# A change to a kernel

A Trainium2 kernel in raw Bass. Each change is traced through the code before it is run; then its result is given, and at the end why.

## The inputs

From the reference program:

~~~python
D_MODEL = 1024
BATCH = 1
SEQ = 512
DEPTH = 2
CTX_LEN = 256
GRID_W = 64
N_EVEN = (DEPTH + 1) // 2
N_ODD = DEPTH // 2
N_MOD = 6
EPS = 1e-6
MIX_WIDTH = D_MODEL
FOURIER_WIDTH = MIX_WIDTH // 2
FOURIER_GROUPS = 4
FOURIER_GROUP_DIM = FOURIER_WIDTH // FOURIER_GROUPS
GLA_HEADS = 4
GLA_VAL_WIDTH = MIX_WIDTH - FOURIER_WIDTH
GLA_DV = GLA_VAL_WIDTH // GLA_HEADS
GLA_DK = GLA_DV // 2
GLA_KEY_WIDTH = GLA_HEADS * GLA_DK
GLA_GATE_RANK = 16
GLA_GATE_TEMP = 16.0
GLA_CHUNK = 64
EVEN_SPLITS = [FOURIER_WIDTH,
               FOURIER_WIDTH + GLA_KEY_WIDTH,
               FOURIER_WIDTH + 2 * GLA_KEY_WIDTH,
               FOURIER_WIDTH + 2 * GLA_KEY_WIDTH + GLA_VAL_WIDTH,
               FOURIER_WIDTH + 2 * GLA_KEY_WIDTH + 2 * GLA_VAL_WIDTH]
EVEN_IN_WIDTH = EVEN_SPLITS[-1] + GLA_GATE_RANK
HEAD_DIM = 128
ATT_HEADS = D_MODEL // HEAD_DIM
ATT_KV_HEADS = 2
ATT_GROUP = ATT_HEADS // ATT_KV_HEADS
Q_WIDTH = ATT_HEADS * HEAD_DIM
Q_BLOCK = 128
CONV_W = 3
def setup_inputs(seed=0):
    out = dict(first_inputs(seed))
    for name, value in second_inputs(seed + 1).items():
        if name != "x":
            out[name + "_2"] = value
    return out
def setup_inputs(seed=0):
    import zlib
    import numpy as np
    out = dict(_drawn_inputs(seed))
    spreads = {}
    factors = {'g_gla_out': 2.735,
     'g_q': 7.678,
     'g_k': 8.0,
     'rw_lnx_g_2': 3.693,
     'rw_lnx_b_2': 5.011,
     'hg_lb_logits_2': 2.741,
     'hg_norm_g_2': 3.788}
    for name, (base, spread) in spreads.items():
        noise = np.random.default_rng([zlib.crc32(name.encode()), seed]).standard_normal(out[name].shape)
        drawn = base * np.exp(spread * noise) if base else spread * noise
        out[name] = jnp.asarray(drawn.astype(out[name].dtype))
    for name, factor in factors.items():
        out[name] = (out[name] * factor).astype(out[name].dtype)
    return out
~~~

## The kernel

This version passes the check below. Parts that the changes do not touch are left out, as marked.

~~~python
from contextlib import ExitStack
from math import exp
import concourse.bass as bass
from concourse import mybir
F32 = mybir.dt.float32
I32 = mybir.dt.int32
ALU = mybir.AluOpType
ACT = mybir.ActivationFunctionType
AX = mybir.AxisListType
MUL, ADD, SUB = ALU.mult, ALU.add, ALU.subtract
P = 128
D = 1024
KD = D // P
LAT, CTX = 512, 256
T = LAT + CTX
# ... lines 16 to 19 left out
KF = DFF // P
# ... lines 21 to 23 left out
NE = 64
# ... lines 25 to 32 left out
COL = {}
# ... lines 34 to 38 left out
OFF = {}
# ... lines 40 to 42 left out
    OFF[_name] = _at
    _at += _n
BIG = _at
BIG_N = 25600
STAT_N = 5500
STAT = BIG + BIG_N
ARENA = STAT + STAT_N
def stage(nc, name, names, early=None):
    st = ExitStack()
    sems = {n: nc.alloc_semaphore(f"{name}_{n}") for n in names.split()}
    sems.update(early or {})
    st.callback(nc.all_engine_barrier)
    st.callback(lambda: nc.clear_and_free_semaphores(list(sems.values())))
    return st, sems
class Count:
    def __init__(self, eng, sem, base=0):
        self.eng, self.sem, self.base, self.n = eng, sem, base, 0
    def done(self, ins):
        ins.then_inc(self.sem, 1)
        self.n += 1
        return ins
    def wait(self):
        self.eng.wait_ge(self.sem, self.base + self.n)
    def link(self, ins):
        self.done(ins)
        self.wait()
def kernel_program(nc, io):
    top = ExitStack()
    with top:
        ar = top.enter_context(nc.sbuf_tensor("arena", [P, ARENA], F32))
        ps = top.enter_context(nc.psum_tensor("psum", [P, 8, 512], F32))
        def at(off, *dims):
            n = 1
            for d in dims:
                n *= d
            v = ar[:, off:off + n]
            if len(dims) == 2:
                v = v.rearrange("p (a b) -> p a b", a=dims[0])
            if len(dims) == 3:
                v = v.rearrange("p (a b c) -> p a b c", a=dims[0], b=dims[1])
            return v
# ... lines 84 to 93 left out
        H = m["at"](BIG, KF, T)
# ... lines 95 to 102 left out
        up = Feed(nc, "up0", io["w_ffn_up"][0], KD)
# ... lines 104 to 113 left out
        up = Feed(nc, "up1", io["w_ffn_up"][1], KD)
        project(nc, m, "ato", ato, m["A"], [LAT] * KD, residual(m, LAT, 1, 2), squares=LAT, then=up)
        down = Feed(nc, "dn1", io["w_ffn_down"][1], KF)
        ffn_up(nc, m, 1, LAT, up, Norm(m, LAT, 3, (1, 3)), down)
        rwp = Feed(nc, "rwp", io["w_in_2"][0:15], KD)
        ctx = {"ctx": nc.alloc_semaphore("ctx2")}
        project(nc, m, "dn1", down, H, [LAT] * KD, residual(m, LAT, 1, 5), squares=LAT, then=rwp,
# ... lines 121 to 123 left out
        project(nc, m, "rwp", rwp, m["A"], sizes, rwkv_in(m, sizes), norm=Norm(m, T, 4, (2, 0)))
        gates, masks = {"gw": nc.alloc_semaphore("rw_gw")}, {"mk": nc.alloc_semaphore("rw_mk")}
        rwkv_keys(nc, m, lambda sp: load_rwkv_gates(sp, m, io, {**gates, **masks}))
        rwkv_gates(nc, m, io, gates)
        rwkv_scan(nc, m, io, masks)
        hgp = Feed(nc, "hgp", io["w_in_2"][15:35], KD)
        rwkv_out(nc, m, io, hgp)
# ... lines 131 to 137 stand in the diff
        project(nc, m, "out", out, m["A"], [LAT] * KD, residual(m, LAT, 2, 2), squares=LAT,
                also=lambda sp: router_tables(sp, m, io, early))
        norm_only(nc, m, "n7", Norm(m, LAT, 5, (2, 3)))
        router(nc, m, io, early)
        experts(nc, m, io)
        final_norm(nc, m, "n8", COL["gfin_2"], io=io)
MOD_PASS = 2048
MOD_PASSES = MT * P // MOD_PASS
def modulations(nc, m, io, then):
    NS = 3
    KH = KD // 2
    NP = 3 * MOD_PASSES
    CH = 2 * NP
    st, s = stage(nc, "mod", "const x zero sc mm rows tr ev own sq ss " + " ".join(f"w{u}" for u in range(NS)))
    slots = m["at"](BIG, NS, KH, MOD_PASS)
    cols, ps, mod, gsc, ident = m["cols"], m["ps"], m["mod"], m["gsc"], m["ident"]
# ... lines 154 to 156 left out
    with st, nc.Block() as block:
        @block.sync
        def _(sp):
            sp.dma_start(cols, io["cols"]).then_inc(s["const"], 16)
            for n in range(CH):
                u = n % NS
                if n >= NS:
                    sp.wait_ge(s["mm"], n - NS + 1)
                sp.dma_start(slots[:, u, :, :].rearrange("p k n -> p (k n)"),
                             io["w_mod_r"][n * P:(n + 1) * P, :]).then_inc(s[f"w{u}"], 16)
            then.begin(m, sp)
# ... lines 168 to 183 left out
        def _(act):
            act.wait_ge(s["const"], 16)
            act.wait_ge(s["zero"], 1)
            cv = cols[:, COL["c"]:COL["c"] + 4 * KD].rearrange("p (g v k) -> p g k v", g=2, v=2)
            act.activation(silu_c[:, 0, :, 0:2], cv[:, 0, :, :], ACT.Silu)
            act.activation(silu_c[:, 1, :, 0:2], cv[:, 1, :, :], ACT.Silu).then_inc(s["sc"], 1)
            for n in range(NP):
                act.wait_ge(s["mm"], 2 * n + 2)
                if n >= 2:
                    act.wait_ge(s["tr"], n - 1)
                act.activation(rows[:, n % 2, :], ps[:, n % 2, :], ACT.Copy).then_inc(s["rows"], 1)
        @block.tensor
        def _(pe):
            def turn(n):
# ... lines 198 to 203 left out
                t.then_inc(s["tr"], 1)
            pe.wait_ge(s["sc"], 1)
# ... lines 206 to 224 left out
        def _(dve):
# ... lines 226 to 232 left out
            for n in range(NP):
                l, t = n // MOD_PASSES, n % MOD_PASSES
                dve.wait_ge(s["tr"], n + 1)
# ... lines 236 to 280 left out
class Norm:
# ... lines 282 to 285 left out
        self.rstd = m["misc"][:, RSTD:RSTD + self.tiles]
# ... lines 287 to 294 left out
    def act(self, act, s):
# ... lines 296 to 299 left out
            act.activation(self.root[:, 0:self.tiles], m["ps"][:, 6, 0:self.tiles], ACT.Sqrt, scale=1.0 / D,
                           bias=m["misc"][:, 0:1]).then_inc(s["nrt"], 1)
        for k in range(KD):
            act.wait_ge(s["nxn"], k + 1)
            for j, a, b in [(0, 0, LAT)] + ([(1, LAT, T)] if self.n == T else []):
                o = act.activation(m["A"][:, k, a:b], self.xn[:, k % 2, a:b], ACT.Identity,
                                   scale=m["gsc"][:, self.gsc, j * KD + k:j * KD + k + 1],
# ... lines 307 to 320 left out
        mm = pe.matmul(m["ps"][:, 6, t:t + 1], ss[:, t * P:(t + 1) * P], m["ones"][:, 0:1], start=True, stop=True)
# ... lines 322 to 324 left out
        mm = pe.matmul(m["ps"][:, 6 + t // 4, t % 4 * P:(t % 4 + 1) * P], rstd[:, t:t + 1].to_broadcast([P, P]), m["ident"],
                       start=True, stop=True)
    mm.then_inc(s["nbc"], 1)
def project(nc, m, name, feed, src, sizes, evac, norm=None, squares=None, then=None, also=None):
    st, s = stage(nc, name, Norm.SEMS + "mm act dve own sq ss", feed.sems)
    ps, kt, N = m["ps"], feed.kt, feed.n
# ... lines 331 to 334 left out
        def _(sp):
            feed.rest(m, sp, s["mm"])
            if also is not None:
                also(sp)
            if then is not None:
                then.behind(m, sp, feed, s["mm"])
# ... lines 341 to 396 left out
def residual(m, n, layer, which):
    def evac(t):
        def run(dve, s, b):
            for j, a, e in ([(0, 0, LAT), (1, LAT, T)] if n == T else [(0, 0, LAT)]):
                x = m["X"][:, t, a:e]
                g = m["mod"][:, layer, j, which * KD + t:which * KD + t + 1]
                ins = dve.scalar_tensor_tensor(x, m["ps"][:, 2 * b + j, 0:e - a], g, x, MUL, ADD)
# ... lines 404 to 406 left out
def ffn_up(nc, m, layer, n, feed, norm, then):
    N = 2 * KF
    st, s = stage(nc, f"up{layer}", Norm.SEMS + "mm cv tp own sl hv", feed.sems)
    ps, A, cols, at = m["ps"], m["A"], m["cols"], m["at"]
    H = at(BIG, KF, T)
# ... lines 412 to 419 left out
        def _(sp):
            feed.rest(m, sp, s["mm"])
            then.behind(m, sp, feed, s["mm"])
# ... lines 423 to 475 left out
    st, s = stage(nc, name, Norm.SEMS)
    with st, nc.Block() as block:
        @block.tensor
        def _(pe):
            norm.pe(pe, s)
        @block.scalar
        def _(act):
            norm.act(act, s)
        @block.vector
        def _(dve):
            norm.dve(dve, s)
def final_norm(nc, m, name, gain, ctx=None, io=None):
    st, s = stage(nc, name, "nsum nrt nrs nbc x sq ss cx cs y", ctx)
    X, ps, misc, at = m["X"], m["ps"], m["misc"], m["at"]
    ss, sq, root = at(NRM_SS, T), at(NRM_SQ, 2, T), at(NRM_RT, 8)
    rstd = misc[:, RSTD:RSTD + 4]
    bank = 6 if io is None else 0
    with st, nc.Block() as block:
        @block.sync
        def _(sp):
            if io is not None:
                for k in range(KD):
                    sp.wait_ge(s["x"], k + 1)
                    sp.dma_start(io["out"][k * P:(k + 1) * P, :], X[:, k, 0:LAT]).then_inc(s["y"], 16)
                sp.wait_ge(s["y"], 16 * KD)
        @block.tensor
        def _(pe):
            if io is None:
                sums_to_tokens(pe, m, s, 4)
            pe.wait_ge(s["nrs"], 1)
            roots_to_columns(pe, m, s, rstd, 4)
# ... lines 507 to 552 left out
EV_CUM = EV_Z + T
EV_TMP = EV_CUM + 4 * T
def fourier(nc, m, io):
    st, s = stage(nc, "fft", "tab g gc o oc")
    at, ps, A = m["at"], m["ps"], m["A"]
# ... lines 558 to 560 left out
    cc, sc = at(o + 8 * LAT, 2, CTX), at(o + 8 * LAT + 2 * CTX, 2, CTX)
    f = at(o + 8 * LAT + 4 * CTX, 2 * P)
    G = at(o + 8 * LAT + 4 * CTX + 2 * P, TT, 2 * P)
    with st, nc.Block() as block:
        @block.sync
        def _(sp):
            sp.dma_start(f, io["dft128"]).then_inc(s["tab"], 16)
            for dst, src in ((cl, "cos_lat"), (sl, "sin_lat"), (cc, "cos_ctx"), (sc, "sin_ctx")):
                sp.dma_start(dst, io[src].rearrange("(k p) n -> p k n", p=P)).then_inc(s["tab"], 16)
# ... lines 570 to 591 left out
        def _(act):
            for g in range(4):
                act.wait_ge(s["g"], g + 1)
                if g:
                    act.wait_ge(s["o"], g)
                act.activation(G.rearrange("p t c -> p (t c)"),
                               ps[:, 0:3, :].rearrange("p a c -> p (a c)"), ACT.Copy).then_inc(s["gc"], 1)
        @block.vector
        def _(dve):
            for g in range(4):
                b = 3 + 2 * (g % 2)
                dve.wait_ge(s["o"], g + 1)
                dve.tensor_copy(A[:, g, :], ps[:, b:b + 2, :].rearrange("p a c -> p (a c)")[:, 0:T]
                                ).then_inc(s["oc"], 1)
def gla_gates(nc, m, io):
    st, s = stage(nc, "glg", "w pre a own")
    at, ps, cols = m["at"], m["ps"], m["cols"]
    wg = at(OFF["W"], 2, 256)
    z = at(EV_Z, T)
    cum = at(EV_CUM, 4, T)
    t1, t2 = at(OFF["W"] + 512, T), at(OFF["W"] + 512 + T, T)
    with st, nc.Block() as block:
        @block.sync
        def _(sp):
            sp.dma_start(wg[0:16, :, :], io["w_gla_gate"].rearrange("d r n -> r d n")).then_inc(s["w"], 16)
        @block.tensor
        def _(pe):
            pe.wait_ge(s["w"], 16)
            for n in range(4):
                lhsT = wg[0:16, n // 2, (n % 2) * P:(n % 2 + 1) * P]
                pe.matmul(ps[:, 2 * n, :], lhsT, z[0:16, 0:LAT], start=True, stop=True)
                pe.matmul(ps[:, 2 * n + 1, 0:CTX], lhsT, z[0:16, LAT:T], start=True, stop=True).then_inc(s["pre"], 1)
        @block.scalar
        def _(act):
            a = Count(act, s["a"])
            for n in range(4):
                b = cols[:, COL["bgate"] + n:COL["bgate"] + n + 1]
                act.wait_ge(s["pre"], n + 1)
                if n:
                    act.wait_ge(s["own"], 3 * n)
                a.link(act.activation(t1, pair_banks(ps, n, T), ACT.Abs, bias=b))
                a.link(act.activation(t1, t1, ACT.Exp, scale=-1.0))
                a.link(act.activation(t1, t1, ACT.Ln, bias=m["misc"][:, 3:4]))
        @block.vector
        def _(dve):
            own = Count(dve, s["own"])
            for n in range(4):
                b = cols[:, COL["bgate"] + n:COL["bgate"] + n + 1]
                dve.wait_ge(s["a"], 3 * n + 1)
                own.link(dve.tensor_scalar(t2, pair_banks(ps, n, T), b, 0.0, ADD, ALU.min))
                dve.wait_ge(s["a"], 3 * n + 3)
                own.link(dve.tensor_tensor(t2, t2, t1, SUB))
                own.link(running_sum(dve, m["rst128"], t2, cum[:, n, :], n // 2))
def running_sum(dve, reset, src, dst, backward):
    if backward:
        return dve.tensor_tensor_scan(dst[:, ::-1], reset, src[:, ::-1], 0.0, MUL, ADD)
    return dve.tensor_tensor_scan(dst, reset, src, 0.0, MUL, ADD)
ROUNDS = [(0, 2, 1, 4, 0), (2, 4, 1, 0, 0), (6, 6, -1, 5, 1)]
HG_IN = BIG
HG_CUM = BIG + 20 * T
# ... lines 652 to 659 stand in the diff
    return m["at"](off, n, T)[:, :, bass.ds(col, w)]
def gated_scan(nc, m, name, cfg, io):
    st, s = stage(nc, name, "tab ref exps vb hat tr trc sc sm o0 o1 zs0 zs1 upd0 upd1 z0 z1 oev own init qc er fown")
    at, ps = m["at"], m["ps"]
    NP, C, sc_, NC = cfg["pairs"], cfg["C"], cfg["scale"], P // cfg["C"]
    ZW = 512 // NP
    o = cfg["base"]
    bufs = {}
    for n, w in (("mu", P), ("ml", P), ("pref", NC * NP), ("dl", NC * NP), ("nref", NC * NP), ("erl", 2 * NC * NP),
                 ("elp", NP), ("st", 8 * P if NP == 4 else 4 * P), ("ep", NP * P), ("en", NP * P)):
        bufs[n], o = o, o + w
    w0 = OFF["W"]
# ... lines 672 to 674 left out
    masks = [at(bufs["mu"], P).bitcast(I32), at(bufs["ml"], P).bitcast(I32)]
# ... lines 676 to 680 left out
    ep, en, qh, kh = (at(bufs[n], NP, P) for n in ("ep", "en", "qh", "kh"))
# ... lines 682 to 687 left out
    chunks = [list(range(NC)), list(range(NC))[::-1]]
    lastcol = [C - 1, 0]
    def rounds(e, body, before=None):
        for j, (first, count, step, t0, d) in enumerate(ROUNDS):
# ... lines 692 to 702 left out
    def after(e, sem, count):
        if not isinstance(count, int) or count:
            e.wait_ge(s[sem], count)
    with st, nc.Block() as block:
        @block.sync
        def _(sp):
            for j in range(2):
                sp.dma_start(masks[j], io["masks"][cfg["masks"][j]]).then_inc(s["tab"], 16)
            sp.dma_start(bm, io["blockmask"][:, 0:ZW] if NP == 4 else io["blockmask2"]).then_inc(s["tab"], 16)
        def pe_body(pe, n, col, d, nxt):
# ... lines 713 to 716 left out
            pe.wait_ge(s["hat"], n + 1)
            for p in range(NP):
                mm = pe.transpose(ps[:, 0, p * P:(p + 1) * P], kh[:, p, :], m["ident"])
            mm.then_inc(s["tr"], 1)
# ... lines 721 to 725 left out
            mm.then_inc(s["sc"], 1)
            pe.wait_ge(s["sm"], n + 1)
            pe.wait_ge(s["trc"], n + 1)
# ... lines 729 to 760 left out
        def act_front(act, n, col, d):
            after(act, "tr", n)
            act.activation(vb, tiles_at(m, cfg["v"], 4, col), ACT.Copy).then_inc(s["vb"], 1)
            act.wait_ge(s["ref"], n + 1)
# ... lines 765 to 767 left out
            cum = at(cfg["cum"][d], NP * T)
# ... lines 769 to 785 left out
        def dve_refs(dve, n, col, d):
            own = Count(dve, s["fown"], n)
            after(dve, "exps", n)
            cum = cfg["cum"][d]
# ... lines 790 to 806 left out
        def dve_body(dve, n, col, d, nxt):
# ... lines 808 to 832 left out
            dst = tiles_at(m, cfg["o"], 4, col)
# ... lines 834 to 841 left out
        def _(pe):
            rounds(pe, pe_body)
        @block.scalar
        def _(act):
            act_front(act, *first_round)
            rounds(act, act_body)
# ... lines 848 to 863 left out
def gla_out(nc, m, then):
    st, s = stage(nc, "glo", "sq mm rt rs sr a b fin own")
    at, ps = m["at"], m["ps"]
    O = at(OFF["A"] + 4 * T, 4, T)
# ... lines 868 to 872 left out
    ps = m["ps"]
    with st, nc.Block() as block:
        @block.sync
        def _(sp):
            then.begin(m, sp)
# ... lines 878 to 894 left out
        def _(pe):
            for h in range(heads):
                b = 2 * (h % 2)
                pe.wait_ge(s["sq"], h + 1)
                if h >= 2:
                    pe.wait_ge(s["rt"], h - 1)
                mm = pe.matmul(ps[:, b, :], ones, sq[:, h % 2, 0:LAT], start=True, stop=True)
                if n == T:
                    mm = pe.matmul(ps[:, b + 1, 0:CTX], ones, sq[:, h % 2, LAT:T], start=True, stop=True)
                mm.then_inc(s["mm"], 1)
        @block.vector
        def _(dve):
            own = Count(dve, s["own"])
            for h in range(heads):
                dve.wait_ge(s["rt"], h + 1)
                x = rs[:, h % 2, 0:n]
                own.link(dve.reciprocal(x, x))
                own.link(dve.tensor_tensor(O[:, h, 0:n], O[:, h, 0:n], x, MUL))
                dve.wait_ge(s["sr"], h + 1)
                dve.scalar_tensor_tensor(O[:, h, 0:n], O[:, h, 0:n], gain(h), r[:, h, 0:n], MUL, MUL
                                         ).then_inc(s["fin"], 1)
def qk_norm_rope(nc, m, io):
    st, s = stage(nc, "qkn", "tab sq mm rt g rot own fin vt")
    at, ps, cols = m["at"], m["ps"], m["cols"]
    qkv = at(BIG, 12, T)
    flat = at(BIG, 12 * T)
    W = OFF["W"]
# ... lines 922 to 924 left out
    def after(e, sem, count):
        if not isinstance(count, int) or count:
            e.wait_ge(s[sem], count)
    with st, nc.Block() as block:
        @block.sync
        def _(sp):
            sp.dma_start(cos, io["rope_cos"]).then_inc(s["tab"], 16)
            sp.dma_start(sin, io["rope_sin"]).then_inc(s["tab"], 16)
            sp.dma_start(perm, io["swap_halves"]).then_inc(s["tab"], 16)
# ... lines 934 to 951 left out
        def _(pe):
            pe.wait_ge(s["tab"], 16 * 3)
            for first, count, h0, off, w in segments:
                def sums(i):
                    pe.wait_ge(s["sq"], i + (first + 1))
                    after(pe, "rt", i + first)
                    pe.matmul(ps[:, 0, 0:w], m["ones"], sq[:, 0:w], start=True, stop=True).then_inc(s["mm"], 1)
# ... lines 959 to 1000 left out
def attention(nc, m, io, then):
    st, s = stage(nc, "att", "sco mx nm ex rs pn tr ptc pv oe")
    at, ps = m["at"], m["ps"]
# ... lines 1004 to 1008 left out
    sm, o = at(o, 3, 4), o + 12
    scale = float(P) ** -0.5
    N = 32
    with st, nc.Block() as block:
        @block.sync
        def _(sp):
            then.begin(m, sp)
        @block.tensor
        def _(pe):
            def scores(g):
                if g >= 2:
                    pe.wait_ge(s["ex"], g - 1)
                b = 2 * (g % 2)
                lhsT, k = qkv[:, g // 4, g % 4 * P:(g % 4 + 1) * P], qkv[:, 8 + g // 16, :]
                pe.matmul(ps[:, b, :], lhsT, k[:, 0:LAT], start=True, stop=True)
                pe.matmul(ps[:, b + 1, 0:CTX], lhsT, k[:, LAT:T], start=True, stop=True).then_inc(s["sco"], 1)
# ... lines 1025 to 1048 left out
        def _(act):
# ... lines 1050 to 1055 left out
            def done(n):
                act.wait_ge(s["pv"], 4 * n + 4)
                act.activation(m["A"][:, n, 0:LAT], ps[:, 6 + n % 2, :], ACT.Copy).then_inc(s["oe"], 1)
# ... lines 1059 to 1092 left out
RW_R, RW_K, RW_V = BIG, BIG + 4 * T, BIG + 8 * T
RW_WD, RW_AD, RW_GD = BIG + 12 * T, BIG + 13 * T, BIG + 14 * T
RW_T1, RW_KK = BIG + 15 * T, BIG + 16 * T
RW_A_HAT = (BIG + 20 * T, OFF["A"] + 4 * T)
RW_R_HAT = (BIG + 24 * T, OFF["W"])
RW_B_HAT = (BIG + 28 * T, BIG + 32 * T)
RW_K_HAT = (OFF["A"], BIG + 36 * T)
RW_BON = OFF["W"] + 4 * T
RW_LAST = RW_BON + 4 * LAT
RW_C = 64
RW_NC = T // RW_C
RW_Y = RW_KK
RW_SCRATCH = [(RW_R, 8 * T), (RW_WD, 2 * T), (RW_T1, T), (RW_Y + 4 * LAT, 4 * T - 4 * LAT)]
def rwkv_in(m, sizes):
    cols, ps = m["cols"], m["ps"]
# ... lines 1108 to 1138 left out
def rwkv_keys(nc, m, loads):
    st, s = stage(nc, "rwk", "t sq mm rt own fin")
    at, ps, cols = m["at"], m["ps"], m["cols"]
    k, kk = at(RW_K, 4, T), at(RW_KK, 4, T)
    sq, rs = at(OFF["W"], 2, T), at(OFF["W"] + 2 * T, 2, T)
    with st, nc.Block() as block:
        @block.sync
        def _(sp):
            loads(sp)
        @block.vector
        def _(dve):
            own = Count(dve, s["own"])
            for p in range(4):
                c = cols[:, COL["k_k"] + p:COL["k_k"] + p + 1]
                dve.tensor_scalar(kk[:, p, :], k[:, p, :], c, None, MUL).then_inc(s["t"], 1)
            for p in range(4):
# ... lines 1155 to 1158 left out
                dve.tensor_tensor(kk[:, p, :], kk[:, p, :], x, MUL).then_inc(s["fin"], 1)
        @block.scalar
        def _(act):
# ... lines 1162 to 1164 left out
            def square(p):
# ... lines 1166 to 1168 left out
                act.activation(sq[:, p % 2, :], kk[:, p, :], ACT.Square).then_inc(s["sq"], 1)
# ... lines 1170 to 1178 left out
        def _(pe):
            for p in range(4):
                b = 2 * (p % 2)
                pe.wait_ge(s["sq"], p + 1)
                if p >= 2:
                    pe.wait_ge(s["rt"], p - 1)
                pe.matmul(ps[:, b, :], m["bones"], sq[:, p % 2, 0:LAT], start=True, stop=True)
                pe.matmul(ps[:, b + 1, 0:CTX], m["bones"], sq[:, p % 2, LAT:T], start=True, stop=True
                          ).then_inc(s["mm"], 1)
def rwkv_gates(nc, m, io, early):
    st, s = stage(nc, "rwg", "pw pa sw sa cu ex t1 ka ea ep en own", early)
    at, ps, cols = m["at"], m["ps"], m["cols"]
    w2, a2 = rwkv_gate_weights(m)
    wd, ad = at(RW_WD, T), at(RW_AD, T)
    r, k, kk = at(RW_R, 4, T), at(RW_K, 4, T), at(RW_KK, 4, T)
    last = at(RW_LAST, 2, 4, RW_NC)
    bon = at(RW_BON, 4, LAT)
    N = 8
    def hat(which, n):
        return at(which[n % 2] + n // 2 * T, T)
    with st, nc.Block() as block:
# ... lines 1200 to 1212 left out
        def _(act):
            def gates(n):
# ... lines 1215 to 1217 left out
                act.activation(hat(RW_A_HAT, n), pair_banks(ps, 0, T), ACT.Sigmoid, bias=cols[:, c:c + 1]).then_inc(s["sw"], 1)
                act.wait_ge(s["pa"], n + 1)
                c = COL["a0"] + 4 * d + p
                act.activation(hat(RW_R_HAT, n), pair_banks(ps, 1, T), ACT.Sigmoid, bias=cols[:, c:c + 1]).then_inc(s["sa"], 1)
            def exps(n):
                d, p = n % 2, n // 2
                a, cum = hat(RW_A_HAT, n), hat(RW_K_HAT, n)
                act.wait_ge(s["ex"], n + 1)
                act.activation(a, a, ACT.Exp, scale=-TAU).then_inc(s["ea"], 1)
                ends = cum.rearrange("p (a c) -> p a c", c=RW_C)[:, :, RW_C - 1 if d == 0 else 0]
                act.activation(last[:, d, p, :], ends, ACT.Exp, scale=-TAU)
                act.wait_ge(s["t1"], n + 1)
                act.wait_ge(s["ka"], n + 1)
                act.activation(hat(RW_R_HAT, n)[:, 0:LAT], cum[:, 0:LAT], ACT.Exp, scale=-TAU).then_inc(s["ep"], 1)
                act.wait_ge(s["ep"], n + 1)
                act.activation(cum, cum, ACT.Exp, scale=TAU).then_inc(s["en"], 1)
            for n in range(0, N, 2):
                gates(n)
# ... lines 1236 to 1258 stand in the diff
            t1 = [at(RW_T1, T), None]
            def front(n):
                d, p = n % 2, n // 2
                ka, rk = (cols[:, COL[c] + p:COL[c] + p + 1] for c in ("k_a", "r_k"))
                dve.wait_ge(s["sw"], n + 1)
# ... lines 1264 to 1269 stand in the diff
                    dve.wait_ge(s["t1"], n + 1)
                    own.link(dve.scalar_tensor_tensor(t, t, 1.0, k[:, p, :], ADD, MUL))
                else:
                    t, z = k[:, p, :], bon[:, p, :]
                    t1[1] = t
                    dve.wait_ge(s["ka"], n + 1)
                    own.link(dve.tensor_scalar(x, x, -1.0, ka, ADD, MUL))
                    dve.scalar_tensor_tensor(t, x, 1.0, t, ADD, MUL).then_inc(s["t1"], 1)
                    dve.wait_ge(s["t1"], n + 1)
                    own.link(dve.tensor_tensor(z, t[:, 0:LAT], t1[0][:, 0:LAT], ADD))
                    dve.scalar_tensor_tensor(z, z, rk, r[:, p, 0:LAT], MUL, MUL)
            def back(n):
                a, b, e = hat(RW_A_HAT, n), hat(RW_B_HAT, n), hat(RW_K_HAT, n)
                dve.wait_ge(s["ea"], n + 1)
                dve.scalar_tensor_tensor(a, kk[:, n // 2, :], -1.0, a, MUL, MUL)
# ... lines 1285 to 1290 stand in the diff
                back(n)
                back(n + 1)
def rwkv_gate_weights(m):
    return m["at"](RW_K_HAT[1] + 3 * T, 4 * P), m["at"](RW_B_HAT[1] + 3 * T, 4 * P)
def load_rwkv_gates(sp, m, io, sems):
    w2, a2 = rwkv_gate_weights(m)
    sp.dma_start(w2, io["rw_w2_2"].rearrange("d r n -> (d r) n")).then_inc(sems["gw"], 16)
    sp.dma_start(a2, io["rw_a2_2"].rearrange("d r n -> (d r) n")).then_inc(sems["gw"], 16)
    sp.dma_start(m["at"](RW_MASKS, 2, 6 * RW_C), io["rw_masks"]).then_inc(sems["mk"], 16)
    sp.dma_start(m["at"](RW_EYE, RW_C), io["rw_eye"]).then_inc(sems["mk"], 16)
RW_MASKS = OFF["rst128"]
RW_EYE = RW_LAST + 2 * 4 * RW_NC
RW_PREFETCH = 3
RW_SEMS = ("sq q2 w wc sk ak r1 R1 q4 q4c u1 u1c rb rbm r2 R2 q8 q8c xh xc t w2 u2 uc g R4 r3 R3 pq pm em r0 v vc bk bc "
           "y zt yc z init")
def rwkv_scan(nc, m, io, early):
    st, s = stage(nc, "rws", RW_SEMS, early)
    at, ps = m["at"], m["ps"]
    regions = [list(x) for x in RW_SCRATCH]
    C = RW_C
    W4 = 4 * C
# ... lines 1312 to 1330 left out
    Q2, P4, Q4, R16, R32, Wb, U, zt = (four() for _ in range(8))
    Q8 = Q2
    masks, eye = at(RW_MASKS, 2, 3, 2 * C), at(RW_EYE, C)
    last = at(RW_LAST, 2, 4, RW_NC)
    Y = at(RW_Y, 4, LAT)
    ident = m["ident"]
    N = 2 * RW_NC
    order = [[8, 9, 10, 11, 0, 1, 2, 3, 4, 5, 6, 7], [11, 10, 9, 8, 7, 6, 5, 4, 3, 2, 1, 0]]
    H = [slice(0, 64), slice(64, 128)]
    def item(j):
        d, i = j % 2, j // 2
        return d, order[d][i], i >= 4
    def hat(which, j, p, h):
        d, c, _ = item(j)
        return at(which[d] + p * T + c * C, C)[H[h], :]
    def a_and_r(j, p, h):
        d, c, emit = item(j)
        step = RW_R_HAT[d] - RW_A_HAT[d]
        return at(RW_A_HAT[d], 2, step)[H[h], 0:2 if emit else 1, p * T + c * C:p * T + (c + 1) * C]
    def bank(b, half=None):
        if half is None:
            return ps[:, b, :]
        return ps[:, b, half * W4:(half + 1) * W4].rearrange("p (a c) -> p a c", a=4)
    def out(b, h, p, half=0):
        return ps[H[h], b, half * W4 + p * C:half * W4 + (p + 1) * C]
    def each(step):
        for p in range(4):
            for h in range(2):
                mm = step(p, h)
        return mm
# ... lines 1361 to 1364 left out
    with st, nc.Block() as block:
        @block.tensor
        def _(pe):
            def after(sem, count):
                if count > 0:
                    pe.wait_ge(s[sem], count)
# ... lines 1371 to 1477 left out
            def fifth(r):
# ... lines 1479 to 1485 left out
                if active(r - 2):
                    j = r - 2
                    d, _, emit = item(j)
# ... lines 1489 to 1516 left out
            def after(sem, count):
                if count > 0:
                    act.wait_ge(s[sem], count)
# ... lines 1520 to 1561 left out
        def _(dve):
            def after(sem, count):
                if count > 0:
                    dve.wait_ge(s[sem], count)
# ... lines 1566 to 1569 left out
            def scores(r):
# ... lines 1571 to 1581 left out
            for d in range(2):
                dve.memset(z[d], 0.0).then_inc(s["init"], 1)
            dve.wait_ge(s["mk"], 32)
            for r in range(-1, N + 2):
                if active(r - 1):
                    j = r - 1
                    d, _, emit = item(j)
                    after("sk", r)
                    after("y", j - 1)
                    if emit:
                        dve.tensor_tensor(AR[j % 2].rearrange("p a b c -> p a (b c)"),
                                          ps[:, 1, :].rearrange("p (a c) -> p a c", a=4),
                                          repeat(masks[:, d, 2, :], 4), MUL).then_inc(s["ak"], 1)
                    else:
                        dve.tensor_tensor(AR[j % 2][:, :, 0, :],
                                          ps[:, 1, :].rearrange("p (a b c) -> p a b c", a=4, b=2)[:, :, 0, :],
                                          repeat(masks[:, d, 2, 0:C], 4), MUL).then_inc(s["ak"], 1)
# ... lines 1599 to 1604 left out
                if active(r - 1) and item(r - 1)[2]:
                    j = r - 1
                    after("rb", j - 7)
                    dve.tensor_tensor(RB[j % 2], bank(2, 0), repeat(masks[:, j % 2, 2, C:2 * C], 4), MUL).then_inc(s["rbm"], 1)
# ... lines 1609 to 1630 left out
                if active(r - 2):
                    j = r - 2
                    d, c, emit = item(j)
                    after("y", j + 1)
                    after("z", j - 1)
                    add(zt, 1, z[d]).then_inc(s["zt"], 1)
                    if emit:
                        dst = Y[:, :, c * C:(c + 1) * C]
                        if j < 16:
                            dve.tensor_scalar(dst, bank(1, 1), 1.0, None, MUL).then_inc(s["yc"], 1)
                        else:
                            add(dst, 1, dst, 1).then_inc(s["yc"], 1)
                    after("zt", j + 1)
                    end = last[:, d, :, c:c + 1].to_broadcast([P, 4, C])
                    dve.tensor_tensor(z[d], zt, end, MUL).then_inc(s["z"], 1)
def rwkv_out(nc, m, io, then):
    st, s = stage(nc, "rwo", "w mm1 mm2 mm3 mm4 yc sq rt own fin")
    at, ps, cols = m["at"], m["ps"], m["cols"]
# ... lines 1649 to 1651 left out
    y, bon, v, gd, done = at(RW_Y, 4, LAT), at(RW_BON, 4, LAT), at(RW_V, 4, T), at(RW_GD, LAT), at(HG_Y, 4, T)
    bones = m["bones"]
    with st, nc.Block() as block:
        @block.sync
        def _(sp):
            sp.dma_start(g2, io["rw_g2_2"]).then_inc(s["w"], 16)
            then.begin(m, sp, RW_PREFETCH)
# ... lines 1659 to 1671 left out
        def _(act):
            for p in range(4):
                act.wait_ge(s["yc"], p + 1)
                if p:
                    act.wait_ge(s["mm2"], p)
                act.activation(sq, y[:, p, :], ACT.Square).then_inc(s["sq"], 1)
                act.wait_ge(s["mm2"], p + 1)
                if p:
                    act.wait_ge(s["fin"], p)
                act.activation(rs, ps[:, 3, :], ACT.Sqrt, scale=1.0 / 64, bias=m["misc"][:, 1:2]).then_inc(s["rt"], 1)
        @block.vector
        def _(dve):
            own = Count(dve, s["own"])
            for p in range(4):
# ... lines 1686 to 1689 left out
                dve.wait_ge(s["mm3"], p + 1)
                if p:
                    dve.wait_ge(s["fin"], p)
                own.done(dve.tensor_tensor(t1, ps[:, 1, :], v[:, p, 0:LAT], MUL))
                dve.wait_ge(s["rt"], p + 1)
                own.link(dve.reciprocal(rs, rs))
                own.link(dve.tensor_tensor(yp, yp, rs, MUL))
# ... lines 1697 to 1711 stand in the diff
            pool.tensor_copy(m["A"][:, 0:4, 0:LAT], at(HG_Y, 4, T)[:, :, 0:LAT])
        @block.scalar
        def _(act):
            act.wait_ge(s["d"], 1)
            act.activation(lb, df, ACT.Sigmoid)
            act.activation(lb1, df, ACT.Sigmoid, scale=-1.0).then_inc(s["lb"], 1)
            for n in range(8):
                act.activation(cum[:, n, :], f[:, n, :], ACT.Sigmoid).then_inc(s["sg"], 1)
                act.wait_ge(s["sg"], 2 * n + 1)
# ... lines 1721 to 1741 stand in the diff
    head_norm(nc, m, st, s, 4, LAT, m["bones"], 64, at(OFF["A"] + 4 * T, 4, T), at(HG_IN + 16 * T, 4, T),
              at(HG_CUM, 2, T), at(HG_CUM + 2 * T, 2, T), lambda h: m["cols"][:, COL["hgn"]:COL["hgn"] + 1], then)
ROWS = LAT + P
EW = 4096 + 2048
RT_TABLE = STAT
RT_ETAB = RT_TABLE + 4 * NE * 2
RT_END = RT_ETAB + 4 * P + 8
SH_EARLY = 2
SH_W = BIG + 2 * EW
RT_RW = BIG
# ... lines 1752 to 1757 left out
def router_tables(sp, m, io, sems):
    at = m["at"]
    sp.dma_start(at(RT_RW, KD, NE), io["router_w_2"].rearrange("(k p) n -> p k n", p=P)).then_inc(sems["w"], 16)
    sp.dma_start(at(RT_RB, NE), io["router_b_2"].to_broadcast([P, NE])).then_inc(sems["w"], 16)
# ... lines 1762 to 1766 left out
def router(nc, m, io, early):
    st, s = stage(nc, "rou", "mm sg own gt tt tc row0 row1 st pos cnt eb ebr z gu si up hd ht htc dn yc shy", early)
    at, ps, A = m["at"], m["ps"], m["A"]
    wgu, wdn = at(SH_W, KD, 2, 256), at(SH_W + 4096, 2, D)
    rw, rb, lower = at(RT_RW, KD, NE), at(RT_RB, NE), at(RT_LOWER, NE)
    before, qnum, iota = at(RT_BEFORE, P), at(RT_QNUM, 2, 5), at(RT_IOTA, P)
    o = RT_FREE
    sc, o = at(o, 4, NE), o + 4 * NE
# ... lines 1775 to 1803 left out
    sg, o = at(o, 256), o + 256
# ... lines 1805 to 1818 left out
    with st, nc.Block() as block:
# ... lines 1820 to 1837 left out
        def _(pe):
# ... lines 1839 to 1852 left out
            for t in range(SH_EARLY):
                if t:
                    pe.wait_ge(s["up"], t)
# ... lines 1856 to 1915 left out
        def _(pool):
            pool.memset(zero, 0.0).then_inc(s["z"], 1)
            for t in range(SH_EARLY):
                pool.wait_ge(s["si"], t + 1)
                pool.wait_ge(s["up"], t + 1)
                if t:
                    pool.wait_ge(s["ht"], t)
                pool.tensor_tensor(hid, sg, su, MUL).then_inc(s["hd"], 1)
        @block.vector
        def _(dve):
# ... lines 1926 to 1980 left out
            for c in range(4):
                back, end = (1, 2) if c < 2 else (0, 3)
# ... lines 1983 to 2017 left out
def experts(nc, m, io):
    NS = 3
    SH = LAT // P - SH_EARLY
    st, s = stage(nc, "moe", "tab wa0 wa1 wa2 wb0 wb1 wb2 wc0 wc1 wc2 gu si hd ht htc dns use yc0 yc1 oh im ix own "
                  "ga0 ga1 ga2 tr trc sc0 sc1 sc2 shy pw all va ids fl0 fl1 fl2 fl3 fs ft fx xz x sq ss")
    at, ps, A, X = m["at"], m["ps"], m["A"], m["X"]
# ... lines 2024 to 2042 left out
    sg, o = at(o, 256), o + 256
# ... lines 2044 to 2065 left out
    def over(e, sub, before=None):
# ... lines 2067 to 2117 left out
                pool.tensor_tensor(m["misc"][:, 31:32], m["misc"][:, 2:3], m["misc"][:, 2:3], ADD).then_inc(s["pw"], 1)
# ... lines 2119 to 2151 left out
            pool.tensor_tensor(m["misc"][:, 30:31], m["misc"][:, 2:3], m["misc"][:, 2:3], ADD).then_inc(s["all"], 1)
# ... lines 2153 to 2314 left out
def shape_constants():
# ... lines 2316 to 2324 left out
    f["rst64"] = np.tile(np.arange(T) % 64 != 0, (P, 1))
# ... lines 2326 to 2363 left out
def kernel(**inputs):
# ... lines 2365 to 2382 left out
    for name, count in COLS:
# ... lines 2384 to 2409 left out
    floats, masks = shape_constants()
# ... lines 2411 to 2414 left out
    io = {k: nc.dram_tensor(k + "_in", v.shape, mybir.dt.from_np(v.dtype), kind="ExternalInput").ap()
          for k, v in arrays.items()}
# ... lines 2417 to 2423 left out
~~~

## The check

Each version is built for the chip and then run in the instruction-level simulator with its race detector on. The run must end, and the outputs must be finite and agree with the reference within bounds. A version can fail by a data race, a semaphore race, a deadlock, NaN or inf, wrong values, a read of memory that it has not written, or a refusal by the build. The simulator fills memory that was never written with NaN and refuses most reads of bytes that still belong to an earlier tile.

## Change 1, to the kernel above

~~~diff
--- before.py
+++ after.py
@@ -131,7 +131,7 @@
         sizes = [LAT] * 4 + [T] * 12 + [LAT] * 4
         project(nc, m, "hgp", hgp, m["A"], sizes, copy_out(m, big, sizes), norm=Norm(m, T, 4, (2, 0), kept=True))
         hgrn_gates(nc, m, io)
-        gated_scan(nc, m, "hgs", HGRN, io)
+        hgrn_scan(nc, m)
         out = Feed(nc, "out", io["w_out_2"], KD)
         hgrn_out(nc, m, io, out)
         early = {n: nc.alloc_semaphore("rou_" + n) for n in ("w", "wsg", "wsd")}
@@ -652,8 +652,6 @@
 HG_Y = BIG + 28 * T
 GLA = dict(pairs=2, C=128, scale=1.0 / 16, q=BIG + 4 * T, k=(BIG + 6 * T, BIG + 6 * T), v=BIG + 12 * T,
            cum=(EV_CUM, EV_CUM + 2 * T), masks=("incl_u", "incl_l"), base=EV_TMP, o=OFF["A"] + 4 * T)
-HGRN = dict(pairs=4, C=64, scale=1.0, q=BIG, k=(BIG + 4 * T, BIG + 8 * T), v=BIG + 12 * T,
-            cum=(HG_CUM, HG_CUM + 4 * T), masks=("incl64_u", "incl64_l"), base=STAT, o=OFF["A"] + 4 * T)
 def repeat(v, n):
     return v.rearrange("p (a c) -> p a c", a=1).to_broadcast([v.shape[0], n, v.shape[1]])
 def tiles_at(m, off, n, col, w=P):
@@ -1236,23 +1234,6 @@
                 gates(n + 1)
                 exps(n)
                 exps(n + 1)
-        @block.gpsimd
-        def _(pool):
-            def front(n):
-                a, aa = hat(RW_A_HAT, n), hat(RW_R_HAT, n)
-                pool.wait_ge(s["cu"], n + 1)
-                pool.tensor_tensor(a, hat(RW_K_HAT, n), a, SUB).then_inc(s["ex"], 1)
-                pool.wait_ge(s["sa"], n + 1)
-                pool.tensor_tensor(hat(RW_B_HAT, n), aa, kk[:, n // 2, :], MUL).then_inc(s["ka"], 1)
-            def back(n):
-                rh = hat(RW_R_HAT, n)[:, 0:LAT]
-                pool.wait_ge(s["ep"], n + 1)
-                pool.tensor_tensor(rh, rh, r[:, n // 2, 0:LAT], MUL)
-            for n in range(0, N, 2):
-                front(n)
-                front(n + 1)
-                back(n)
-                back(n + 1)
         @block.vector
         def _(dve):
             own = Count(dve, s["own"])
@@ -1264,6 +1245,9 @@
                 running_sum(dve, m["rst64"], hat(RW_A_HAT, n), hat(RW_K_HAT, n), d).then_inc(s["cu"], 1)
                 dve.wait_ge(s["sa"], n + 1)
                 x = hat(RW_R_HAT, n)
+                dve.tensor_tensor(hat(RW_B_HAT, n), x, kk[:, p, :], MUL).then_inc(s["ka"], 1)
+                dve.wait_ge(s["cu"], n + 1)
+                dve.tensor_tensor(hat(RW_A_HAT, n), hat(RW_K_HAT, n), hat(RW_A_HAT, n), SUB).then_inc(s["ex"], 1)
                 if d == 0:
                     t = t1[0]
                     dve.tensor_scalar(t, x, -1.0, ka, ADD, MUL).then_inc(s["t1"], 1)
@@ -1285,6 +1269,9 @@
                 dve.wait_ge(s["en"], n + 1)
                 own.link(dve.tensor_tensor(b, b, e, MUL))
                 dve.tensor_tensor(e, e, t1[n % 2], MUL)
+                rh = hat(RW_R_HAT, n)[:, 0:LAT]
+                dve.wait_ge(s["ep"], n + 1)
+                dve.tensor_tensor(rh, rh, r[:, n // 2, 0:LAT], MUL)
             for n in range(0, N, 2):
                 front(n)
                 front(n + 1)
@@ -1697,15 +1684,24 @@
                 own.link(dve.tensor_scalar(yp, yp, gg, bb, MUL, ADD))
                 own.link(dve.tensor_tensor(yp, yp, t1, ADD))
                 dve.tensor_tensor(done[:, p, 0:LAT], ps[:, 2, :], yp, MUL).then_inc(s["fin"], 1)
+HG_Q_HAT = (OFF["W"], OFF["W"] + 4 * LAT)
+HG_STEP = STAT
+HG_SCRATCH = HG_STEP + 8 * RW_NC
 def hgrn_gates(nc, m, io):
-    st, s = stage(nc, "hgg", "d lb sg ln own")
+    st, s = stage(nc, "hgg", "d lb sg ln cu mid ep en own g")
     at, cols = m["at"], m["cols"]
-    q = at(HG_IN, 4 * T)
+    q = at(HG_IN, 4, T)
     f, cum = at(HG_IN + 4 * T, 8, T), at(HG_CUM, 8, T)
-    W = OFF["W"]
-    lf = at(W, 2, T)
-    df, lb, lb1 = at(W + 2 * T, 8), at(W + 2 * T + 8, 8), at(W + 2 * T + 16, 8)
+    step = at(HG_STEP, 8, RW_NC)
+    o = HG_SCRATCH
+    lf, ref, fall = at(o, 2, T), at(o + 2 * T, 8, RW_NC), at(o + 2 * T + 8 * RW_NC, 8, RW_NC)
+    o += 2 * T + 16 * RW_NC
+    df, lb, lb1 = at(o, 8), at(o + 8, 8), at(o + 16, 8)
     lg = cols[:, COL["lb"]:COL["lb"] + 16].rearrange("p (d e k) -> p e d k", d=2, e=2)
+    def q_hat(n):
+        return at(HG_Q_HAT[n // 4], 4, LAT)[:, n % 4, :]
+    def chunks(n):
+        return cum[:, n, :].rearrange("p (a c) -> p a c", c=RW_C)
     with st, nc.Block() as block:
         @block.gpsimd
         def _(pool):
@@ -1721,21 +1717,165 @@
                 act.activation(f[:, n, :], f[:, n, :], ACT.Sigmoid, scale=-1.0).then_inc(s["sg"], 1)
             act.wait_ge(s["lb"], 1)
             act.wait_ge(s["sg"], 16)
-            act.activation(q, q, ACT.Silu)
+            act.activation(q[:, :, 0:LAT], q[:, :, 0:LAT], ACT.Silu)
             for n in range(8):
                 if n >= 2:
-                    act.wait_ge(s["own"], n - 1)
+                    act.wait_ge(s["cu"], n - 1)
                 act.activation(lf[:, n % 2, :], cum[:, n, :], ACT.Ln, scale=lb1[:, n:n + 1], bias=lb[:, n:n + 1]
                                ).then_inc(s["ln"], 1)
+            for n in range(8):
+                act.wait_ge(s["mid"], n + 1)
+                act.activation(q_hat(n), cum[:, n, 0:LAT], ACT.Exp).then_inc(s["ep"], 1)
+                act.wait_ge(s["ep"], n + 1)
+                act.activation(cum[:, n, :], cum[:, n, :], ACT.Exp, scale=-1.0).then_inc(s["en"], 1)
+            act.wait_ge(s["g"], 1)
+            act.activation(step, step, ACT.Exp)
         @block.vector
         def _(dve):
+            own = Count(dve, s["own"])
             dve.tensor_tensor(df.rearrange("p (d k) -> p d k", d=2), lg[:, 0, :, :], lg[:, 1, :, :], SUB
                               ).then_inc(s["d"], 1)
-            own = Count(dve, s["own"])
+            def centre(n):
+                last = RW_C - 1 if n < 4 else 0
+                dve.wait_ge(s["cu"], n + 1)
+                x = chunks(n)
+                own.link(dve.tensor_scalar(ref[:, n, :], x[:, :, RW_C // 2], 1.0, None, MUL))
+                own.link(dve.tensor_tensor(fall[:, n, :], x[:, :, last], ref[:, n, :], SUB))
+                dve.tensor_tensor(x, x, ref[:, n, :].rearrange("p (a c) -> p a c", c=1).to_broadcast([P, RW_NC, RW_C]), SUB
+                                  ).then_inc(s["mid"], 1)
             for n in range(8):
                 dve.wait_ge(s["ln"], n + 1)
-                own.done(running_sum(dve, m["rst64"], lf[:, n % 2, :], cum[:, n, :], n // 4))
-                dve.tensor_scalar(f[:, n, :], f[:, n, :], lb1[:, n:n + 1], None, MUL)
+                running_sum(dve, m["rst64"], lf[:, n % 2, :], cum[:, n, :], n // 4).then_inc(s["cu"], 1)
+                if n:
+                    centre(n - 1)
+            centre(7)
+            e = RW_NC - 1
+            own.done(dve.tensor_tensor(step[:, 0:4, 0:e], fall[:, 0:4, 0:e], ref[:, 0:4, 1:e + 1], ADD))
+            own.done(dve.tensor_tensor(step[:, 0:4, e:e + 1], fall[:, 0:4, e:e + 1], ref[:, 0:4, 0:1], ADD))
+            own.done(dve.tensor_tensor(step[:, 4:8, 1:e + 1], fall[:, 4:8, 1:e + 1], ref[:, 4:8, 0:e], ADD))
+            own.link(dve.memset(step[:, 4:8, 0:1], 0.0))
+            dve.memset(m["misc"][:, 31:32], 0.0).then_inc(s["g"], 1)
+            for n in range(8):
+                dve.wait_ge(s["ep"], n + 1)
+                dve.scalar_tensor_tensor(q_hat(n), q[:, n % 4, 0:LAT], 64.0 ** -0.5, q_hat(n), MUL, MUL)
+                dve.wait_ge(s["en"], n + 1)
+                dve.scalar_tensor_tensor(cum[:, n, :], f[:, n, :], lb1[:, n:n + 1], cum[:, n, :], MUL, MUL)
+def hgrn_scan(nc, m):
+    st, s = stage(nc, "hgs", "sc sm tr trc up o oe zt z init")
+    at, ps = m["at"], m["ps"]
+    C = RW_C
+    W4 = 4 * C
+    o = HG_SCRATCH
+    S = [at(o + u * W4, 4, C) for u in range(2)]
+    kvT = [at(o + 2 * W4 + u * 2 * W4, 2, 4, C) for u in range(2)]
+    z = [at(o + 6 * W4 + d * W4, 4, C) for d in range(2)]
+    zt = [at(o + (8 + d) * W4, 4, C) for d in range(2)]
+    step = at(HG_STEP, 2, 4, RW_NC)
+    masks = at(RW_MASKS, 2, 6, C)
+    O, v = at(OFF["A"] + 4 * T, 4, T), at(HG_IN + 12 * T, 4, T)
+    ident = m["ident"]
+    N = 2 * RW_NC
+    order = [[8, 9, 10, 11, 0, 1, 2, 3, 4, 5, 6, 7], [11, 10, 9, 8, 7, 6, 5, 4, 3, 2, 1, 0]]
+    H = [slice(0, 64), slice(64, 128)]
+    def item(j):
+        d, i = j % 2, j // 2
+        return d, order[d][i], i >= 4
+    def k_hat(j, p, h):
+        d, c, _ = item(j)
+        return at(HG_CUM + (4 * d + p) * T + c * C, C)[H[h], :]
+    def q_hat(j, p, h):
+        d, c, _ = item(j)
+        return at(HG_Q_HAT[d] + p * LAT + c * C, C)[H[h], :]
+    def bank(b):
+        return ps[:, b, 0:W4].rearrange("p (a c) -> p a c", a=4)
+    def out(b, h, p, half=0):
+        return ps[H[h], b, half * W4 + p * C:half * W4 + (p + 1) * C]
+    def each(step):
+        for p in range(4):
+            for h in range(2):
+                mm = step(p, h)
+        return mm
+    with st, nc.Block() as block:
+        @block.tensor
+        def _(pe):
+            def after(sem, count):
+                if count > 0:
+                    pe.wait_ge(s[sem], count)
+            def ahead(j):
+                u = j % 2
+                _, c, emit = item(j)
+                after("trc", j - 1)
+                each(lambda p, h: pe.matmul(out(2 + u, h, p), k_hat(j, p, h), ident[H[h], H[h]], start=True, stop=True))
+                each(lambda p, h: pe.matmul(out(2 + u, h, p, 1), v[H[h], p, c * C:(c + 1) * C], ident[H[h], H[h]],
+                                            start=True, stop=True)).then_inc(s["tr"], 1)
+                if emit:
+                    after("sm", j - 9)
+                    each(lambda p, h: pe.matmul(out(u, h, p), k_hat(j, p, h), q_hat(j, p, h), start=True, stop=True)
+                         ).then_inc(s["sc"], 1)
+            def sums(j):
+                u = j % 2
+                d, _, emit = item(j)
+                after("trc", j + 1)
+                after("zt", j - 1)
+                each(lambda p, h: pe.matmul(out(4 + u, h, p), kvT[u][H[h], 0, p, :], kvT[u][H[h], 1, p, :],
+                                            start=True, stop=True)).then_inc(s["up"], 1)
+                if emit:
+                    after("sm", j - 7)
+                    after("z", j - 1)
+                    after("oe", j - 9)
+                    for p in range(4):
+                        for h in range(2):
+                            pe.matmul(out(6 + u, h, p), z[d][H[h], p, :], q_hat(j, p, h), start=True, stop=False)
+                        for h in range(2):
+                            mm = pe.matmul(out(6 + u, h, p), kvT[u][H[h], 1, p, :], S[u][H[h], p, :], start=False, stop=True)
+                    mm.then_inc(s["o"], 1)
+            ahead(0)
+            for j in range(N):
+                if j + 1 < N:
+                    ahead(j + 1)
+                sums(j)
+        @block.scalar
+        def _(act):
+            for j in range(N):
+                act.wait_ge(s["tr"], j + 1)
+                if j >= 2:
+                    act.wait_ge(s["up"], j - 1)
+                if j >= 10:
+                    act.wait_ge(s["o"], j - 9)
+                act.activation(kvT[j % 2].rearrange("p a b c -> p (a b c)"), ps[:, 2 + j % 2, :], ACT.Copy).then_inc(s["trc"], 1)
+        @block.vector
+        def _(dve):
+            def after(sem, count):
+                if count > 0:
+                    dve.wait_ge(s[sem], count)
+            def scores(j):
+                if item(j)[2]:
+                    after("sc", j - 7)
+                    after("o", j - 9)
+                    dve.tensor_tensor(S[j % 2], bank(j % 2), repeat(masks[:, j % 2, 5, :], 4), MUL).then_inc(s["sm"], 1)
+            def state(j):
+                u = j % 2
+                d, c, emit = item(j)
+                after("up", j + 1)
+                after("z", j - 1)
+                dve.tensor_tensor(zt[d], bank(4 + u), z[d], ADD).then_inc(s["zt"], 1)
+                if emit:
+                    after("o", j - 7)
+                    dst = O[:, :, c * C:(c + 1) * C]
+                    if j < 16:
+                        dve.tensor_scalar(dst, bank(6 + u), 1.0, None, MUL).then_inc(s["oe"], 1)
+                    else:
+                        dve.tensor_tensor(dst, bank(6 + u), dst, ADD).then_inc(s["oe"], 1)
+                after("zt", j + 1)
+                dve.tensor_tensor(z[d], zt[d], step[:, d, :, c:c + 1].to_broadcast([P, 4, C]), MUL).then_inc(s["z"], 1)
+            for d in range(2):
+                dve.memset(z[d], 0.0).then_inc(s["init"], 1)
+            dve.wait_ge(s["init"], 2)
+            scores(0)
+            for j in range(N):
+                if j + 1 < N:
+                    scores(j + 1)
+                state(j)
 def hgrn_out(nc, m, io, then):
     st, s = stage(nc, "hgo", "sq mm rt rs sr a b fin own")
     at = m["at"]
~~~

### Trace

1. Hunks in order.
- Main program: `gated_scan(..., HGRN, io)` becomes `hgrn_scan(nc, m)`, and the `HGRN` dict goes.
- `rwkv_gates`: the Pool block goes. Its products (`ex`, `ka`, and the r product on `RW_R_HAT`) move to Vector.
- `hgrn_gates`: `lf`, `ref`, `fall`, `step` move to STAT. q_hat goes in W, and `cum` becomes k_hat. New semaphores are `cu mid ep en g`.
- `hgrn_scan` is new: PSUM banks 0/1 scores, 2/3 transposes, 4/5 updates, 6/7 outputs; buffers S, kvT, z, zt; output O at A+4T.

2. `rwkv_gates` front. The removed Pool waits were `cu`, `sa` and `ep`. Vector waits `sa` n+1 before `hat(RW_B_HAT, n)` is formed, then `dve.wait_ge(s["cu"], n + 1)` before the SUB reads the scan's result. For d=1 the in-place change of x sits behind the existing `ka` wait. ACT overwrites R_HAT only after `t1` and `ka`, so both readers of x are finished.

3. `rwkv_gates` back. The r product waits `ep` n+1. `b` was written with `ka`, and ACT waited `ka` before `en`, so the `en` wait covers it. Can the order deadlock? front(n) needs only sw/sa from `gates(n)`, which ACT issues before `exps(n)`. The weights at `RW_K_HAT[1] + 3 * T` and `RW_B_HAT[1] + 3 * T` are overwritten at n=7, after sw=8 and sa=8 respectively. This hunk holds.

4. `hgrn_gates` space. 96 + 1536 + 192 + 24 = 1848 words in a STAT of 5500. q_hat takes 8*512 = 4096 words of W, and the rwkv layout already reaches RW_EYE past W+5120. q is now silu'd only over 0:LAT, matching sizes `[LAT] * 4`.

5. `hgrn_gates` ordering. Ln of n=2 waits cu 1, so scan 0 has finished with lf slot 0. `centre(0)` waits cu 1; each of its two small ops is linked; the broadcast subtraction raises `mid`. ACT waits mid, writes q_hat, waits ep, then exponentiates cum in place. Vector waits ep and en before its products. `own.link` on the memset waits every step write, then `g` releases ACT's exp of `step`. No cycle: ACT's Ln loop needs only cu.

6. Algebra. z holds S_prev*exp(ref_c). The new z is zt*exp(fall_c + ref_next). Forward order 8..11, 0..7 needs fall[11]+ref[0], which is written. Backward needs ref[c-1], also written; step[:, 4:8, 0] is 0 and harmless at the end. Does the 64**-0.5 factor disagree with `scale=1.0`? GLA's 1/16 there equals the gate temperature, so that field scales exponents; the old q scaling is not printed, and a head norm follows. Mask slot 5 of the (2,6,C) view is `masks[:, d, 2, C:2C]`, the one used for RB, loaded in an earlier stage. Multiplying would turn an inf score into NaN; exponents of centred 64-step sums would have to pass about 88, and the printed inputs cannot settle that.

7. Scan space. 96 + 10*256 = 2656 words, inside STAT. Matmul orientation: k_hat^T q_hat gives [s,t], kvT[0]^T kvT[1] gives [k,v], and both output terms give [v,t]. All sit in partition halves 64h.

8. PSUM groups in banks 6/7. For each p, h=0 and h=1 start and are both open. The Trainium skill's PSUM page says a first matmul clears bits over bank × written quadrants; the halves use different quadrants, and group p is complete before p+1 starts. Data of finished groups stays.

9. Banks and buffers by count. ahead(j) waits trc j-1, which is the copy of j-2. Scores wait sm j-9; j=10 needs 1, the mask multiply of j=8. sums(j) waits zt j-1 for bank 4+u and oe j-9 for bank 6+u. ACT waits up j-1 and o j-9 before reusing kvT. PE reads z after z j-1, which is state(j-2). Vector overwrites z after o j-7. First trips j=0,1: `init` 2 is waited. Last, j=23: up 24, o 16, both reached.

10. O itself. Is the accumulation into O ordered on Vector? j=15: d=1, i=7, c=4, so `dve.tensor_scalar(dst, ...)` writes O chunk 4 with oe becoming 8. j=16: d=0, i=8, order[0][8] = 4, so `dve.tensor_tensor(dst, bank(6 + u), dst, ADD)` reads the same chunk 4. The two are consecutive states.

11. Waits between them. Vector order is scores(16), state(15), scores(17), state(16). After the chunk-4 write: zt 16 (raised before that write), sc 10, o 8, up 17, z 15 (state 14), o 9. Do any reach the write through PE? ahead(17) waited sm 8 and trc 16. sums(16) waited trc 17, zt 15, sm 9, z 15 and oe 7. sm 9 is scores(16), issued before state(15); oe 7 is j=14. ACT's trc waits involve only tr, up and o. Nothing waits for oe 8, z 16, sm 10 or zt 17 before the read.

12. Does queue order close it? The Trainium skill's Vector page warns that the DRAIN does not make a same-engine read-after-write safe. It also reports that one intervening op removed the stale read on silicon, and three ops intervene here (z product, scores 17, zt add). That is a measured effect, not a semaphore order, and the check asks for order. The surrounding code waits on own results even in adjacent uses, such as `after("zt", j + 1)` and `act.wait_ge(s["ep"], n + 1)`.

13. Other pairs. j=17 uses c=3, written at j=14: o 10 needs oe 8, so it is ordered. j=18 uses c=5, written at j=13, which is ordered too. Only the crossover chunk 4 lacks a wait. Double-buffering banks 6/7 leaves the oe wait two items behind.

14. Weighing. The gates hunks, banks, groups and algebra close. The pair at j=15/16 on O chunk 4 is unordered by any semaphore on every schedule, and should be reported as a race. The remaining doubt is whether three intervening Vector ops count as order for the detector; the inf-times-mask risk is secondary. The forecast is a data race.

Verdict before the run: it fails with a data race (chance of passing: 27 in 100).

### Result

The version failed with a data race.

~~~text
RaceCondition: Single-core race (core 0)
READ(arena) without proper synchronization with prior op WRITE(arena) which is DVE instruction #1535, but this READ is only synchronized with DVE instructions through #1534.
Prior Instruction I-18196 : DVE TensorScalarPtr wait:S[hgs_o]>=8 out=[dt.float32@arena_set+12579:[[52127, 128], [768, 4], [1, 64]]] in=[dt.float32@psum_set+3584:[[4096, 128], [1, 256]], 1] op0=AluOpType.mult reverse0=False op1=AluOpType.bypass reverse1=False apply_transpose=False is_tensor_scalar_addr=False is_scalar_tensor_tensor=False is_tensor_tensor_scan=False negate_second_output=False  update:S[hgs_oe]++1
Current Instruction I-18206 : DVE TensorTensor wait:S[hgs_o]>=9 out=[dt.float32@arena_set+12579:[[52127, 128], [768, 4], [1, 64]]] in=[dt.float32@psum_set+3072:[[4096, 128], [1, 256]], dt.float32@arena_set+12579:[[52127, 128], [768, 4], [1, 64]]] op=AluOpType.add  update:S[hgs_oe]++1
~~~

## Trying a fix

Steps 10 and 11 found this fault. `hgs_o` >= 8 with PSUM offset 3584 (bank 7) is j=15's write of O chunk 4; `hgs_o` >= 9 with 3072 (bank 6) is j=16's read at arena offset 12579. Vector must wait for `oe` 8, which is j - 8.

~~~diff
--- before.py
+++ after.py
@@ -1866,4 +1866,5 @@
                         dve.tensor_scalar(dst, bank(6 + u), 1.0, None, MUL).then_inc(s["oe"], 1)
                     else:
+                        after("oe", j - 8)
                         dve.tensor_tensor(dst, bank(6 + u), dst, ADD).then_inc(s["oe"], 1)
                 after("zt", j + 1)
~~~

At j=16 the new wait asks for `oe` 8, raised by state(15) itself; later trips likewise ask for the preceding state's increment. Vector has already issued each one, so no cycle arises. The z and kvT reuses are counted correctly in the trace. What remains is a fault hidden behind the race: wrong values from the mask or the scale, or an overflow of a masked score. These look less likely than a pass. Chance of passing: 83 in 100.

The patched version passed the check.

The run confirms that the race is gone and that no other failure shows in the check; the patched version was not run on a chip. The patch cures the fault and keeps the whole change. From j=17 the wait asks for more than the read needs, since sums(j) already waited for `oe` j - 9. "Vector must wait for `oe` 8" is too strict: z 16, sm 10 or zt 17 would also follow the write.

## Why change 1 failed

The deciding rule comes from the message: a read on Vector needs a wait or an explicit drain that covers the earlier write, even on one engine. The Trainium skill's Vector page agrees that the DRAIN does not make such a read safe. Before the change `gated_scan` wrote this buffer; its ordering lines are left out. On a chip, that page measured one intervening Vector op as removing the stale read, and three stand here. That is a measurement and not a guaranteed order, and neither version was run on a chip.

The trace in hindsight. The forecast was right, and steps 10 and 11 decided it; both hold.

The result settles step 14's doubt: the checker does not take three intervening Vector ops as order. The patched version passed, so the 64**-0.5 factor and the state algebra of step 6 held within the check's bounds, and the inf score that step 6 feared did not spoil the outputs on these inputs. Step 6's reading of `scale=1.0` as an exponent factor rested on left-out lines. Step 13's claim that later pairs are ordered holds: sums(j) waits oe j-9, item j-2, and only j=15 and 16 are neighbours on one chunk.

To carry over. When two directions add into one output buffer, find the item where their orders cross and check that some wait before the accumulating read reaches the write of the same chunk or a later Vector instruction, even on the same Vector queue; a bank-reuse wait that lags two items does not cover a write one item back.
